# A change to a kernel

A Trainium2 kernel in raw Bass. Each change is traced through the code before it is run; then its result is given, and at the end why.

## The inputs

From the reference program:

~~~python
D_MODEL = 1024
BATCH = 1
SEQ = 256
DEPTH = 2
D_MIX = D_MODEL
HEAD_DIM = 64
A_HEADS = 6
A_DIM = A_HEADS * HEAD_DIM
IDX_HEADS = 4
IDX_DIM = 64
TOPK_MAX = 256
Q_BLOCK = 128
B_HEADS = 6
B_DK = 64
B_DV = 64
B_DIM = B_HEADS * B_DV
HGRN_CHUNK = 64
C_GROUPS = 4
C_DIM = D_MIX - A_DIM - B_DIM
C_GROUP_DIM = C_DIM // C_GROUPS
C_CHUNK = 128
ROPE_THETA = 10000.0
F_DENSE = 2816
N_EXPERTS = 8
TOP_K = 2
F_EXPERT = 3584
N_DENSE = (DEPTH + 1) // 2
N_MOE = DEPTH // 2
EPS = 1e-6
IN_WIDTHS = (A_DIM, HEAD_DIM, HEAD_DIM, IDX_HEADS * IDX_DIM, IDX_DIM, IDX_HEADS, B_HEADS * B_DK, B_HEADS * B_DK, B_HEADS * B_DV, B_HEADS * B_DV, 2 * C_DIM)
IN_DIM = sum(IN_WIDTHS)
N_HEADS = 16
HEAD_DIM_2 = D_MODEL // N_HEADS
HD = N_HEADS * HEAD_DIM_2
ROT_DIM = HEAD_DIM_2 // 4
ROPE_THETA_2 = 500000.0
N_KV_GROUPS = 2
HEADS_PER_GROUP = N_HEADS // N_KV_GROUPS
CMP_LEN = 32
CMP_STRIDE = 16
CMP_HIDDEN = 256
SLC_LEN = 64
SLC_TOPK = 16
WIN = 512
D_FF = 2816
CONV_W = 3
RMS_EPS = 1e-6
def setup_inputs(seed=0):
    out = dict(first_inputs(seed))
    for name, value in second_inputs(seed + 1).items():
        if name != "x":
            out[name + "_2"] = value
    return out
def setup_inputs(seed=0):
    import zlib
    import numpy as np
    out = dict(_drawn_inputs(seed))
    spreads = {}
    factors = {'hgrn_out_norm': 5.776,
     'gmlp_vnorm_g': 6.969,
     'gmlp_vnorm_b': 5.397,
     'gmlp_b_s': 8.0,
     'a_norm_2': 4.771,
     'a_b_f_2': 2.905,
     'a_q_gain_2': 8.0,
     'a_k_gain_2': 7.431,
     'kv_norm_2': 8.0,
     'kc_pe_2': 8.0,
     'vc_pe_2': 62.87,
     'kc_gain_2': 22.422,
     'ks_gain_2': 8.0,
     'kw_gain_2': 8.0,
     'b_norm_2': 8.0,
     'b_b_gate_2': 47.689,
     'b_q_gain_2': 8.0,
     'f_norm_2': 2.732,
     'f_conv_b_2': 5.722}
    for name, (base, spread) in spreads.items():
        noise = np.random.default_rng([zlib.crc32(name.encode()), seed]).standard_normal(out[name].shape)
        drawn = base * np.exp(spread * noise) if base else spread * noise
        out[name] = __import__('jax').numpy.asarray(drawn.astype(out[name].dtype))
    for name, factor in factors.items():
        out[name] = (out[name] * factor).astype(out[name].dtype)
    return out
~~~

## The kernel

This version passes the check below. Parts that the changes do not touch are left out, as marked.

~~~python
from contextlib import ExitStack, contextmanager
import numpy as np
import concourse.bass as bass
from concourse import mybir
F32 = mybir.dt.float32
F32R = mybir.dt.float32r
I32 = mybir.dt.int32
U32 = mybir.dt.uint32
ALU = mybir.AluOpType
ACT = mybir.ActivationFunctionType
AX = mybir.AxisListType
P = 128
D = 1024
KC = D // P
T = 256
TB = T // P
HD = 64
# ... lines 18 to 22 left out
B_HEADS = 6
BD = B_HEADS * HD
# ... lines 25 to 39 left out
LEVELS = 7
AQ, AK, AV, IQ, IK, IW, BQ, BF, BI, BG, CU = 0, 384, 448, 512, 768, 832, 836, 1220, 1604, 1988, 2372
C_ID = 0
# ... lines 43 to 48 left out
C_IOTA = C_INV2 + 8
C_E = C_IOTA + P
C_LM = C_E + (LEVELS + 2) * P
C_END = C_LM + LEVELS * P
AT = [0, P]
def constants():
# ... lines 55 to 69 left out
    for level in range(LEVELS):
# ... lines 71 to 76 left out
        same = p // (2 * m) == f // (2 * m)
        c[:, C_LM + level * P:C_LM + (level + 1) * P] = same & right & (p % (2 * m) < m)
    c[:, C_E + LEVELS * P:C_E + (LEVELS + 1) * P] = p > f
    c[:, C_E + (LEVELS + 1) * P:C_E + (LEVELS + 2) * P] = p <= f
# ... lines 81 to 89 left out
    def got(self, sem, k=1):
        self.waited[sem] = self.waited.get(sem, 0) + k
        return self._value(self.waited[sem], sem)
    def sent(self, sem, k=1):
        self.signalled[sem] = self.signalled.get(sem, 0) + k
        return self._value(self.signalled[sem], sem)
    @contextmanager
    def loop(self, n, rates):
        before = (dict(self.waited), dict(self.signalled))
# ... lines 99 to 107 left out
def build(nc, a, consts, out):
    with ExitStack() as ctx:
        def semaphore(name):
            return ctx.enter_context(nc.semaphore(name))
# ... lines 112 to 154 left out
        heads_tr = semaphore("heads_tr")
        heads_sb = semaphore("heads_sb")
# ... lines 157 to 176 left out
        decay_sum = semaphore("decay_sum")
        decay = semaphore("decay")
# ... lines 179 to 204 left out
        y_free = semaphore("y_free")
        act_ready = semaphore("act_ready")
        cond_tr = semaphore("cond_tr")
        cond_cols = semaphore("cond_cols")
        heads_ready = semaphore("heads_ready")
        idx_scores = semaphore("idx_scores")
# ... lines 211 to 216 stand in the diff
        spatial = semaphore("spatial")
        router_logits = semaphore("router_logits")
        fa_logf_ready = semaphore("fa_logf_ready")
        fa_cumsum = semaphore("fa_cumsum")
        dup_ready = semaphore("dup_ready")
        blk_lo = semaphore("blk_lo")
        cmp_out = semaphore("cmp_out")
        kc_normed = semaphore("kc_normed")
        dve_step = semaphore("dve_step")
# ... lines 226 to 238 left out
        with nc.sbuf_tensor("raw", [P, RAW, SLOT], F32) as raw:
# ... lines 240 to 242 left out
        xT_hi = sb("xT_hi", [P, KC, T], F32R)
        xT_lo = sb("xT_lo", [P, KC, T], F32R)
        aT_hi = sb("aT_hi", [P, NT, T], F32R)
        aT_lo = sb("aT_lo", [P, NT, T], F32R)
        X = sb("X", [P, TB, D])
        Zf = sb("Z", [P, TB * FA_DIM])
        mix = sb("mix", [P, TB, D])
        const = sb("const", [P, C_END])
# ... lines 251 to 253 left out
        ps = ctx.enter_context(nc.psum_tensor("ps", [P, 8, 512], F32))
        ident = const[:, C_ID:C_ID + P]
        ones = const[:, C_M01 + P:C_M01 + 2 * P]
# ... lines 257 to 261 left out
        class Cut:
            def __init__(self, t, at=0):
                self.t, self.at = t, at
            def __call__(self, size_, rows=P, **dims):
                s = self.t[0:rows, self.at:self.at + size_]
                self.at += size_
                assert self.at <= self.t.shape[1], self.at
# ... lines 269 to 283 left out
        posi = small[:, sm.at:sm.at + 3].bitcast(I32)
        sm.at += 3
        top8 = sm(8)
        top_i = small[:, sm.at:sm.at + 8].bitcast(U32)
        sm.at += 8
# ... lines 289 to 295 left out
        overflow = small[:, sm.at:sm.at + 1].bitcast(I32)
        sm.at += 1
# ... lines 298 to 303 left out
        ar = Cut(arena)
        mod = ar(3 * D, m=3)
        a1 = ar.at
        attP = ar(1024)
        attT = ar(1024)
        rope_t = [ar(224) for _ in range(4)]
        headsT = ar(12 * T, n=12)
        idx_rel = ar(1024)
        idx_acc = ar(256)
# ... lines 313 to 320 stand in the diff
        h_t1 = Cut(arena, a1 + 3072)(768, b=2)
        h_t2 = Cut(arena, a1 + 3840)(768, b=2)
        h_kk = Cut(arena, a1 + 4608)(768, b=2)
        h_lb = Cut(arena, a1 + 6144)(768, b=2)
        h_t3 = Cut(arena, a1 + 5376)(768, b=2)
        h_O = Cut(arena, a1)(768, b=2)
        h_sq = Cut(arena, a1 + 768)(768, b=2)
        h_sg = Cut(arena, a1 + 1536)(768, b=2)
        ar.at = a1 + 3072
# ... lines 330 to 333 left out
        ar.at = 0
        kvT = ar(4 * T, n=4, rows=HD)
# ... lines 336 to 338 left out
        b2 = ar.at
# ... lines 340 to 344 left out
        ar.at = b2 + 2048
# ... lines 346 to 349 left out
        ar.at = b2
# ... lines 351 to 354 left out
        ar.at = b2
# ... lines 356 to 358 left out
        peT = ar(16)
        blk32 = ar(480, l=16)
        hidT = ar(60, c=2)
        w2c = ar(256)
        kc_n = ar(128, rows=N_CMP, g=2)
        kc_t = ar(128, rows=N_CMP, g=2)
# ... lines 365 to 370 stand in the diff
        act_f = ar(1024)
        conv_end = b2 + 176 + 512 + 2048
        if conv_end > a1:
            act_g = Cut(arena, conv_end)(1024)
            act_f = Cut(arena, conv_end + 1024)(1024)
        em = Cut(arena, conv_end)
# ... lines 377 to 382 left out
        lb_rows = Cut(arena, a1 + 6912)(768, b=2)
# ... lines 384 to 390 left out
        def rows(w, c0, nk, f0, nf):
            return w[c0 * P:(c0 + nk) * P, f0:f0 + nf].rearrange("(k p) f -> p k f", p=P)
# ... lines 393 to 436 left out
        def _(sp):
# ... lines 438 to 440 left out
            def load(src, nk, nf):
# ... lines 442 to 445 left out
                dst = raw[:, r, 0:nk * nf].rearrange("p (k f) -> p k f", k=nk)
                sp.dma_start(dst, src).then_inc(raw_full[r], 16)
# ... lines 448 to 475 left out
            for name in ORDER:
                if name in SL:
                    for nk, nf, src in SL[name]:
                        load(src, nk, nf)
# ... lines 480 to 503 left out
        def _(pool):
            counts = Counts(pool)
            got, sent = counts.got, counts.sent
            def load(dst, src, sem, **how):
                pool.dma_start(dst, src, **how).then_inc(sem, 16)
# ... lines 509 to 569 left out
        def _(act):
# ... lines 571 to 573 left out
            def split():
# ... lines 575 to 579 left out
                act.activation(w_hi[:, k % HI, 0:LEN[k]], raw[:, r, 0:LEN[k]], ACT.Copy).then_inc(w_hi_ready, 1)
# ... lines 581 to 586 left out
            def experts(to, base):
# ... lines 588 to 592 left out
                def act_high():
                    act.wait_ge(to.act_tr, got(to.act_tr))
                    act.activation(aT_hi[:, :, 0:P], ps[:, 2, :].rearrange("p (j t) -> p j t", j=NT),
                                   ACT.Copy).then_inc(to.act_hi, 1)
                def gathered_high(e):
                    x0 = e % 2 * P
                    act.wait_ge(to.gathered, got(to.gathered))
                    for k in range(2):
                        act.activation(xT_hi[:, 4 * k:4 * k + 4, x0:x0 + P],
                                       ps[:, 6 + k, :].rearrange("p (c t) -> p c t", c=4),
                                       ACT.Copy).then_inc(to.xg_hi_ready, 1)
                def back_columns():
                    act.wait_ge(to.back_tr, got(to.back_tr))
                    act.activation(backT, ps[:, 3, 0:T], ACT.Copy).then_inc(to.back_sb, 1)
                def expert_rows(k):
                    act.wait_ge(w_used, k + 1)
                    act.activation(e_out.rearrange("p (k n) -> p k n", k=2), ps[:, 4:6, :],
                                   ACT.Copy).then_inc(to.out_sb, 1)
# ... lines 611 to 631 left out
            def to_columns():
                for k in range(4):
                    act.wait_ge(tr_psum, got(tr_psum))
                    act.activation(xT_hi[:, 2 * k:2 * k + 2, :],
                                             ps[:, k, :].rearrange("p (k t) -> p k t", k=2), ACT.Copy).then_inc(xT_hi_ready, 1)
            def square_sums(src):
                for b in range(TB):
                    act.activation(H[:, b, :], src[:, b, :], ACT.Square, accum_out=sumsq[:, b:b + 1]).then_inc(sumsq_ready, 1)
# ... lines 640 to 648 left out
            def attend(bufs, T_, sizes):
                def exps(i):
                    nh, W = sizes[i]
                    act.wait_ge(att_centred, got(att_centred))
                    for h in range(nh):
                        s = bufs[i % 2][:, h * 256:h * 256 + W]
                        last = act.activation(s, s, ACT.Exp, bias=negmax[:, i % 2, h:h + 1],
# ... lines 656 to 658 left out
                for i, (nh, W) in enumerate(sizes):
                    if i + 1 < len(sizes):
                        exps(i + 1)
                    kw = min(W, P)
                    n_cols = nh * ((W + P - 1) // P) * P
                    act.wait_ge(att_tr, got(att_tr))
                    for k in range((n_cols + 511) // 512):
                        w = min(512, n_cols - 512 * k)
                        last = act.activation(T_[0:kw, 512 * k:512 * k + w], ps[0:kw, 6 + k, 0:w], ACT.Copy)
                    last.then_inc(att_trcopied, 1)
            def copy_heads(dst, banks, rows_):
                act.wait_ge(heads_tr, got(heads_tr))
                for k, (bank, w) in enumerate(banks):
                    act.activation(dst[0:rows_, 512 * k:512 * k + w], ps[0:rows_, bank, 0:w], ACT.Copy).then_inc(heads_sb, 1)
# ... lines 673 to 676 left out
            def group(base, nt, conv):
                nsl = 2 if nt == NT else 1
                upto(base + 2 * nsl - 1 + HI - 1)
                for j in range(nt):
                    if conv:
                        act.wait_ge(conv_done, got(conv_done))
                        g = cgate[:, j * T:(j + 1) * T]
                    else:
                        act.wait_ge(up_done, got(up_done))
                        g = ps[:, j, 0:T]
                    act.activation(act_g[:, j * T:(j + 1) * T], g, ACT.Silu).then_inc(silu_done, 1)
                    act.wait_ge(act_prod, got(act_prod))
                    act.activation(aT_hi[:, j, :], act_f[:, j * T:(j + 1) * T], ACT.Copy).then_inc(act_hi, 1)
# ... lines 690 to 698 left out
            def cond_columns():
                act.wait_ge(cond_ready, got(cond_ready))
                act.activation(xT_hi[:, 0:4, :].rearrange("p a (b m) -> p (a b) m", b=2),
                                         condT.unsqueeze(2).to_broadcast([P, KC, P]), ACT.Copy).then_inc(cond_hi, 1)
            for l in range(2):
# ... lines 704 to 709 left out
                if l:
                    act.wait_ge(lb_diff, got(lb_diff))
                    act.activation(h_t2[:, :, :], lb_rows, ACT.Exp).then_inc(lb_exp, 1)
# ... lines 713 to 715 left out
                act.activation(h_t1, h_t1, ACT.Exp, scale=-1.0).then_inc(lf_exp, 1)
# ... lines 717 to 719 left out
                if l:
                    act.wait_ge(lf_abs, got(lf_abs))
                    act.activation(h_t1, h_t1, ACT.Exp, scale=-1.0).then_inc(lf_exp, 1)
                    act.wait_ge(lf_exp, sent(lf_exp))
                    act.wait_ge(lf_one, got(lf_one))
                    act.activation(h_t1, h_t1, ACT.Ln).then_inc(lf_ln, 1)
                    act.activation(h_t3[:, 0, :], h_lb[:, 1, :], ACT.Exp).then_inc(lb_comp, 1)
# ... lines 727 to 740 stand in the diff
                act.wait_ge(gelu_uv, sent(gelu_uv))
                root(stat_a[:, 0:12])
                act.wait_ge(ws_tr, got(ws_tr))
                act.activation(wsT.rearrange("p g n -> p (g n)"), ps[:, 0, :], ACT.Copy).then_inc(ws_sb, 1)
                act.activation(bsT, ps[:, 1, 0:4], ACT.Copy).then_inc(ws_sb, 1)
                root(stat_b[:, 0:2])
# ... lines 747 to 753 left out
                else:
                    for b in range(TB):
                        act.wait_ge(gate_diff, got(gate_diff))
                        act.activation(ew[:, 1:2], ew[:, 0:1], ACT.Exp).then_inc(gate_exp, 1)
# ... lines 758 to 779 left out
            act.activation(stat_b, stat_b, ACT.Exp, scale=-1.0).then_inc(lf_exp, 1)
# ... lines 781 to 784 left out
            for hb in range(4):
                act.wait_ge(heads_tr, got(heads_tr))
                for dst, bank in ((qTb, 0), (kTb, 4)):
                    for k in range(2):
                        act.activation(dst[0:66, 512 * k:512 * k + 512], ps[0:66, bank + k, :], ACT.Copy).then_inc(heads_sb, 1)
# ... lines 790 to 792 left out
            def conv_layer(name):
                act.wait_ge(conv_tr, got(conv_tr))
                act.activation(convT, ps[:, 7, 0:176], ACT.Copy).then_inc(conv_sb, 1)
# ... lines 796 to 802 left out
            for n_ in "kv":
                act.wait_ge(raw_tr, got(raw_tr))
                act.activation(rawT, ps[:, 2, :], ACT.Copy).then_inc(raw_sb, 1)
                act.activation(peT, ps[:, 3, 0:16], ACT.Copy).then_inc(raw_sb, 1)
                act.wait_ge(blk_ready, got(blk_ready))
                act.activation(xT_hi[:, 0:2, :].rearrange("p a t -> p (a t)")[:, 0:480],
                                         blk32.rearrange("p l n -> p (l n)"), ACT.Copy).then_inc(blk_hi, 1)
# ... lines 810 to 814 left out
                if n_ == "k":
                    root(stat_a[0:N_CMP, 0:2])
                    act.wait_ge(kc_tr, got(kc_tr))
                    act.activation(kcT[:, :, 0:N_CMP],
                                             ps[0:HD, 7, 0:32].rearrange("p (g n) -> p g n", g=2)[:, :, 0:N_CMP],
                                             ACT.Copy).then_inc(kc_sb, 1)
# ... lines 821 to 826 left out
            for hb in range(4):
                copy_heads(nqT, [(0, 512), (1, 512)], HD)
                attend(nsa_bufs, attT2, [(4, W) for b in range(TB) for W in (N_CMP, (b + 1) * P, (b + 1) * P)])
# ... lines 830 to 833 left out
        def _(pe):
# ... lines 835 to 871 left out
            def to_columns(src):
# ... lines 873 to 880 left out
            def attend(bufs, T_, parts):
                def scores(i):
                    q, k, v, nh, W = parts[i]
# ... lines 884 to 888 left out
                for i, (q, k, v, nh, W) in enumerate(parts):
# ... lines 890 to 898 left out
                    for h in range(nh):
                        for c in range(nch):
                            u = h * nch + c
                            at = h * 256 + c * P
# ... lines 903 to 952 left out
            def experts(to):
                def rows_slot(e, bank, part):
                    x0 = e % 2 * P
                    hi, lo = slot(4)
                    for k in range(4):
                        c = 4 * part + k
                        last = three(ps[:, bank, :], xT_hi[:, c, x0:x0 + P], xT_lo[:, c, x0:x0 + P], hi[:, k, :],
                                     lo[:, k, :], c == 0, c == KC - 1)
                    last.then_inc(w_used, 1)
                def hidden_columns():
                    pe.wait_ge(to.act_rows, got(to.act_rows))
                    for j in range(NT):
                        last = pe.transpose(ps[:, 2, j * P:(j + 1) * P], e_act[:, j * P:(j + 1) * P], ident)
# ... lines 966 to 986 left out
                def back_columns():
                    for b in range(TB):
                        last = pe.transpose(ps[:, 3, b * P:(b + 1) * P], back[:, b, :], ident)
# ... lines 990 to 1031 left out
            pe.transpose(ps[:, 7, 0:KC], cond_rows, ident[0:KC, 0:KC]).then_inc(cond_tr, 1)
            for l in range(2):
# ... lines 1034 to 1040 left out
                for col in [AQ + HD * h for h in range(A_HEADS)] + [AK] + [IQ + HD * h for h in range(IDX_HEADS)] + [IK]:
                    for b in range(TB):
                        last = pe.transpose(ps[0:HD, u // 4, (u % 4) * P:(u % 4 + 1) * P], z[:, b, col:col + HD], ident)
                        u += 1
                last.then_inc(heads_tr, 1)
                pe.wait_ge(heads_sb, got(heads_sb, 6))
                for b in range(TB):
                    W = (b + 1) * P
                    for h in range(IDX_HEADS):
                        last = pe.matmul(ps[:, 2 * b + h // 2, (h % 2) * 256:(h % 2) * 256 + W],
                                         headsT[0:HD, 7 + h, b * P:(b + 1) * P], headsT[0:HD, 11, 0:W],
                                         start=True, stop=True)
                    last.then_inc(idx_scores, 1)
                pe.wait_ge(idx_taken, got(idx_taken))
                attend(att_bufs, attT, [
                    (lambda h, b=b, hb=hb: headsT[0:HD, 3 * hb + h, b * P:(b + 1) * P],
                     lambda h, b=b: headsT[0:HD, 6, 0:(b + 1) * P],
                     lambda h, c: z[:, c, AV:AV + HD], 3, (b + 1) * P)
                    for b in range(TB) for hb in range(2)])
# ... lines 1060 to 1104 stand in the diff
                for g in range(C_GROUPS):
                    pe.transpose(ps[:, 0, g * P:(g + 1) * P], ws[:, g, :], ident)
                pe.transpose(ps[:, 1, 0:4], bs_rows, ident[0:4, 0:4]).then_inc(ws_tr, 1)
                pe.wait_ge(ws_sb, got(ws_sb, 2))
                pe.wait_ge(v_normed, got(v_normed))
                for b in range(TB):
                    for g in range(C_GROUPS):
# ... lines 1112 to 1115 left out
                to_columns(mix)
# ... lines 1117 to 1122 left out
                else:
# ... lines 1124 to 1130 left out
                    tri = const[:, C_E + (LEVELS + 1) * P:C_E + (LEVELS + 2) * P]
# ... lines 1132 to 1150 left out
            tri = const[:, C_E + (LEVELS + 1) * P:C_E + (LEVELS + 2) * P]
# ... lines 1152 to 1155 left out
            for hb in range(4):
                for src, bank in ((qa, 0), (ka, 4)):
                    for h in range(4):
                        for b in range(TB):
                            c = (4 * hb + h) * 66
                            last = pe.transpose(ps[0:66, bank + h // 2, (h % 2) * T + b * P:(h % 2) * T + (b + 1) * P],
                                                src[:, b, c:c + 66], ident)
                last.then_inc(heads_tr, 1)
                pe.wait_ge(heads_sb, got(heads_sb, 4))
                attend(fa_bufs, attT2, [
                    (lambda h, b=b: qTb[0:66, h * T + b * P:h * T + (b + 1) * P],
                     lambda h, b=b: kTb[0:66, h * T:h * T + (b + 1) * P],
                     lambda h, c: z[:, c, 2 * D + (4 * hb + h) * HD:2 * D + (4 * hb + h + 1) * HD], 4, (b + 1) * P)
                    for b in range(TB)])
            to_columns(mix)
            linear("fa_out")
            def conv_layer(l):
                pe.wait_ge(ld_conv, 32 * (l + 1))
                for j in range(4):
                    last = pe.transpose(ps[:, 7, j * 44:(j + 1) * 44], conv_rows[0:44, j, :], ident[0:44, 0:44])
# ... lines 1176 to 1184 left out
            for i, c0 in enumerate((256, 320, 512, 576)):
                for b in range(TB):
                    last = pe.transpose(ps[0:HD, i // 2, (i % 2) * T + b * P:(i % 2) * T + (b + 1) * P],
                                        z[:, b, c0:c0 + HD], ident)
            last.then_inc(heads_tr, 1)
            pe.wait_ge(heads_sb, got(heads_sb, 2))
            for i, name in enumerate("kv"):
                pe.wait_ge(dup_ready, got(dup_ready))
                for g in range(2):
                    for b in range(TB):
                        pe.transpose(ps[:, 2, g * T + b * P:g * T + (b + 1) * P], rawdup[:, b, g * P:(g + 1) * P], ident)
                pe.wait_ge(ld_cmp, 32 * (i + 1))
                pe.transpose(ps[:, 3, 0:16], pe_rows, ident[0:16, 0:16]).then_inc(raw_tr, 1)
# ... lines 1198 to 1219 left out
                if name == "k":
                    pe.wait_ge(kc_normed, got(kc_normed))
                    for g in range(2):
                        last = pe.transpose(ps[0:HD, 7, g * 16:g * 16 + N_CMP], kc_n[:, g, :],
                                            ident[0:N_CMP, 0:N_CMP])
# ... lines 1225 to 1230 left out
            for hb in range(4):
                for h in range(4):
                    for b in range(TB):
                        c = (4 * hb + h) * HD
                        last = pe.transpose(ps[0:HD, h // 2, (h % 2) * T + b * P:(h % 2) * T + (b + 1) * P],
                                            z[:, b, c:c + HD], ident)
                last.then_inc(heads_tr, 1)
                pe.wait_ge(heads_sb, got(heads_sb, 2))
# ... lines 1239 to 1253 left out
        def _(dve):
# ... lines 1255 to 1267 left out
            def step(ins):
                ins.then_inc(dve_step, 1)
                dve.wait_ge(dve_step, sent(dve_step))
            def tt(o, x, y, op):
                step(dve.tensor_tensor(o, x, y, op))
# ... lines 1273 to 1319 left out
            def into_rows(width):
                z = zrows(width)
                def evac(gi, bank, f, nf):
                    step(dve.tensor_copy(z[:, 0, f:f + nf], ps[:, bank, 0:nf]))
                    dve.tensor_copy(z[:, 1, f:f + nf], ps[:, bank + 1, 0:nf]).then_inc(lin_evac, 1)
# ... lines 1325 to 1338 left out
            def ada(name):
# ... lines 1340 to 1348 left out
                def evac(gi, bank, f, nf):
                    dve.tensor_tensor(flat[:, f:f + nf], flat[:, f:f + nf], ps[:, bank, 0:nf], ALU.add).then_inc(lin_evac, 1)
# ... lines 1351 to 1367 left out
            def rope(x, nh, half, cos, sin, tmp, rows_=P):
# ... lines 1369 to 1372 left out
                for o, x_, y in ((t[0], x1, cb), (t[1], x2, sb_), (t[2], x2, cb), (t[3], x1, sb_)):
                    dve.tensor_tensor(o, x_, y, ALU.mult).then_inc(dve_step, 1)
                dve.wait_ge(dve_step, sent(dve_step, 4))
                tt(x1, t[0], t[1], ALU.subtract)
                tt(x2, t[2], t[3], ALU.add)
            def attend(bufs, parts):
                def maxima(i):
                    nh, W, mask, _, _ = parts[i]
                    dve.wait_ge(att_scores, got(att_scores))
                    for h in range(nh):
                        dve.tensor_tensor_reduce(
# ... lines 1384 to 1386 left out
                            accum_out=rowmax[:, i % 2, h:h + 1]).then_inc(dve_step, 1)
                    dve.wait_ge(dve_step, sent(dve_step, nh))
# ... lines 1389 to 1405 left out
            def take_into(dst):
                def take(o, r):
                    nh = r.shape[1]
                    dve.tensor_tensor(dst.rearrange("p (h d) -> p h d", h=nh), o, r.unsqueeze(2).to_broadcast([P, nh, HD]), ALU.mult).then_inc(att_taken, 1)
# ... lines 1410 to 1530 left out
            def head_norm(dst, src, nh, g, rows_=P, sq=None):
                x = src
                t = sq[0:rows_, 0:nh * HD].rearrange("p (h d) -> p h d", h=nh)
                tt(t, x, x, ALU.mult)
                step(dve.tensor_reduce(stat_a[0:rows_, 0:nh], t, AX.X, ALU.add))
                inv_root(stat_a[0:rows_, 0:nh], stat_a[0:rows_, 0:nh], HD)
                tt(dst, x, stat_a[0:rows_, 0:nh].unsqueeze(2).to_broadcast([rows_, nh, HD]), ALU.mult)
                tt(dst, dst, g[0:rows_, :].unsqueeze(1).to_broadcast([rows_, nh, HD]), ALU.mult)
            upto(0)
            step(dve.memset(tick, 0.0))
            dve.wait_ge(ld_const, 16)
            dve.wait_ge(ld_first, 48)
            step(dve.tensor_copy(posf[:, 0:2], posi[:, 0:2]))
            for b in range(TB):
                angles(posf[:, b:b + 1], const[:, C_INV1:C_INV1 + 32], 32, sin1[:, b, :], cos1[:, b, :])
# ... lines 1546 to 1549 left out
            step(dve.tensor_copy(condT, ps[:, 7, 0:KC]))
            dve.wait_ge(ld_x, 16)
            lp_loads = 0
            for l in range(2):
# ... lines 1554 to 1559 left out
                for b in range(TB):
                    for c0, nh in ((AQ, 7), (IQ, 5)):
                        rope(z[:, b, c0:c0 + nh * HD].rearrange("p (h d) -> p h d", h=nh), nh, 32,
# ... lines 1563 to 1565 left out
                for b in range(TB):
                    W = (b + 1) * P
                    dve.wait_ge(idx_scores, got(idx_scores))
                    rel = idx_rel.rearrange("p (h w) -> p h w", h=4)
                    for k in range(2):
                        ts(rel[:, 2 * k:2 * k + 2, 0:W],
                           ps[:, 2 * b + k, :].rearrange("p (h w) -> p h w", h=2)[:, :, 0:W],
# ... lines 1573 to 1576 left out
                    s = idx_acc[:, 0:W]
                    ts(s, rel[:, 0, 0:W], iw_half[:, b, 0:1], ALU.mult)
                    for h in range(1, IDX_HEADS):
                        stt(s, rel[:, h, 0:W], iw_half[:, b, h:h + 1], s, ALU.mult, ALU.add)
                    tt(s, s, const[:, C_M01 + AT[b]:C_M01 + AT[b] + W], ALU.mult)
                    tt(s, s, const[:, C_NEG + AT[b]:C_NEG + AT[b] + W], ALU.add)
                    for _ in range(TOPK // 8):
                        step(dve.max(top8, s))
                        step(dve.match_replace(s, top8, s, GONE))
                    ts(topw[:, 0:W], s, GONE / 2, ALU.is_gt, NEG, ALU.mult)
                    tt(dsa_mask[:, b, 0:W], topw[:, 0:W], const[:, C_NEG + AT[b]:C_NEG + AT[b] + W], ALU.add)
                attend(att_bufs, [(3, (b + 1) * P, dsa_mask[:, b, 0:(b + 1) * P],
                                   take_into(mix[:, b, 192 * hb:192 * hb + 192]), None)
                                  for b in range(TB) for hb in range(2)])
                F = z[:, :, BF:BF + BD]
# ... lines 1592 to 1606 left out
                log_sigmoid(h_LF, F, h_t1)
                if l:
                    lb = h_lb[:, 0:1, :].to_broadcast([P, TB, BD])
                    lcomp = h_lb[:, 1:2, :].to_broadcast([P, TB, BD])
                    tt(h_LF, h_LF, lcomp, ALU.add)
                    tt(h_t2, h_LF, lb, ALU.subtract)
                    tt(h_LF, h_LF, lb, ALU.max)
# ... lines 1614 to 1617 left out
                    dve.wait_ge(lf_one, sent(lf_one))
                    dve.wait_ge(lf_ln, got(lf_ln))
                    tt(h_LF, h_LF, h_t1, ALU.add)
                    dve.wait_ge(lb_comp, got(lb_comp))
                dve.wait_ge(kk_sig, got(kk_sig))
                if l:
                    tt(h_kk, h_kk, h_t3[:, 0:1, :].to_broadcast([P, TB, BD]), ALU.mult)
# ... lines 1625 to 1655 stand in the diff
                beat().then_inc(ws_free, 1)
                dve.wait_ge(ws_free, sent(ws_free))
                tt(h_sq, h_O, h_O, ALU.mult)
                step(dve.tensor_reduce(stat_a[:, 0:12], h_sq.rearrange("p b (h d) -> p (b h) d", d=HD), AX.X, ALU.add))
                inv_root(stat_a[:, 0:12], stat_a[:, 0:12], HD)
                o4 = h_O.rearrange("p b (h d) -> p (b h) d", d=HD)
                tt(o4, o4, stat_a[:, 0:12].unsqueeze(2).to_broadcast([P, 12, HD]), ALU.mult)
                lp_loads += 48
                dve.wait_ge(ld_lp, lp_loads)
                tt(o4, o4, onorm.unsqueeze(1).to_broadcast([P, 12, HD]), ALU.mult)
                dve.wait_ge(gate_silu, got(gate_silu))
                tt(mix[:, :, BD:2 * BD], h_O, h_sg, ALU.mult)
                dve.wait_ge(ld_ws, 32 * (l + 1))
                dve.tensor_tensor(ws, ws, const[:, C_M01:C_M01 + P].unsqueeze(1).to_broadcast([P, 4, P]), ALU.mult).then_inc(ws_masked, 1)
# ... lines 1670 to 1672 left out
                step(dve.tensor_reduce(stat_a[:, 0:2], V, AX.X, ALU.add))
# ... lines 1674 to 1677 left out
                step(dve.tensor_reduce(stat_b[:, 0:2], g_t, AX.X, ALU.add))
# ... lines 1679 to 1681 left out
                dve.tensor_tensor(V, V, vn_b.unsqueeze(1).to_broadcast([P, TB, C_DIM]), ALU.add).then_inc(v_normed, 1)
                dve.wait_ge(v_normed, sent(v_normed))
                dve.wait_ge(spatial, got(spatial))
                for b in range(TB):
                    tt(g_t[:, b, :].rearrange("p (g d) -> p g d", g=4),
                       ps[:, 2 + b, 0:C_DIM].rearrange("p (g d) -> p g d", g=4),
                       bsT.unsqueeze(2).to_broadcast([P, 4, HD]), ALU.add)
                dve.tensor_tensor(mix[:, :, 2 * BD:D], g_t, z[:, :, CU:CU + C_DIM], ALU.mult).then_inc(rows_ready, 1)
# ... lines 1690 to 1704 left out
                else:
                    dve.wait_ge(router_logits, got(router_logits))
                    step(dve.tensor_copy(logits.rearrange("p b e -> p (b e)"), ps[:, 4, 0:16]))
                    iota = const[:, C_IOTA:C_IOTA + 8]
                    for b in range(TB):
                        step(dve.max(top8, logits[:, b, :]))
                        step(dve.max_index(top_i, top8, logits[:, b, :]))
                        step(dve.tensor_copy(top_f, top_i))
# ... lines 1713 to 1716 left out
                        step(dve.reciprocal(ew[:, 2:3], ew[:, 2:3]))
# ... lines 1718 to 1726 left out
                    step(dve.tensor_reduce(most, ps[:, 5, 16:24], AX.X, ALU.max))
                    ts(most, most, float(P), ALU.is_gt)
                    dve.tensor_copy(overflow, most).then_inc(overflow_known, 1)
                    step(dve.memset(acc, 0.0))
                    dve.wait_ge(overflow_known, 1)
                    more_than_128 = dve.value_load(overflow[0:1, 0:1], min_val=0, max_val=1)
                    made = counts.signalled[dve_step]
# ... lines 1734 to 1738 left out
                    added = counts.signalled[dve_step] - made
                    with dve.Else():
                        for sem, total, more in ((w_lo_ready, ROUTED, MOE_SLOTS), (dve_step, made, added)):
# ... lines 1742 to 1764 left out
            step(dve.tensor_copy(posf[:, 0:2], posi[:, 0:2]))
            step(dve.tensor_copy(posf[0:N_CMP, 2:3], posi[0:N_CMP, 2:3]))
            inv2 = const[:, C_INV2:C_INV2 + 8]
# ... lines 1768 to 1778 left out
            tt(fa_logf, z[:, :, 3 * D:FA_DIM], bf_b.unsqueeze(1).to_broadcast([P, TB, HEADS2]), ALU.add)
# ... lines 1780 to 1783 left out
            for src0, dst, g in ((0, qa, qg), (D, ka, kg)):
# ... lines 1785 to 1838 left out
            for i, name in enumerate("kv"):
# ... lines 1840 to 1846 left out
                for s in range(2):
                    part = slice(s * HD, (s + 1) * HD)
                    for g in range(2):
                        src = rawT[part, g * T:(g + 1) * T].rearrange("p (n l s) -> p s l n", l=8, s=2)[:, s, :, :]
# ... lines 1851 to 1882 left out
            dve.tensor_tensor(z[:, :, D:NSA_DIM], z[:, :, D:NSA_DIM], bgate.unsqueeze(1).to_broadcast([P, TB, 3 * HEADS2]), ALU.add).then_inc(bgate_added, 1)
# ... lines 1884 to 1891 left out
            def take_gated(b, hb, kind):
                def take(o, r):
                    g0 = D + kind * HEADS2 + 4 * hb
                    tt(r, r, z[:, b, g0:g0 + 4], ALU.mult)
                    dst = mix[:, b, 256 * hb:256 * hb + 256].rearrange("p (h d) -> p h d", h=4)
                    rb = r.unsqueeze(2).to_broadcast([P, 4, HD])
                    if kind == 0:
                        dve.tensor_tensor(dst, o, rb, ALU.mult).then_inc(att_taken, 1)
# ... lines 1900 to 1947 left out
~~~

## The check

Each version is built for the chip and then run in the instruction-level simulator with its race detector on. The run must end, and the outputs must be finite and agree with the reference within bounds. A version can fail by a data race, a semaphore race, a deadlock, NaN or inf, wrong values, a read of memory that it has not written, or a refusal by the build. The simulator fills memory that was never written with NaN and refuses most reads of bytes that still belong to an earlier tile. The race detector takes semaphore waits and drains, with what follows from them, as order. Queue order serves between TensorE's matmuls and transposes, except in the row-tile case below; on another engine it does not order a compute instruction's write after an earlier compute instruction's read, whatever the distance. It also counts as data races, when nothing orders them, two engines on one PSUM bank and 32-partition quadrant, reads included; two matmuls from different row tiles of one tiling mode into one bank and quadrant; and two Pool instructions in which different Q7 cores both read or both write the same 16 partitions, the cores being counted from each operand's start partition. A wait on an engine's compute instruction covers its earlier compute instructions. Most reads of SBUF or PSUM bytes last written under another tensor's name are refused, padding included.

## Change 1, to the kernel above

~~~diff
--- before.py
+++ after.py
@@ -211,6 +211,8 @@
         rec_rows = semaphore("rec_rows")
         level_prod = semaphore("level_prod")
         weighted = semaphore("weighted")
+        rec_tr = semaphore("rec_tr")
+        rec_cols = semaphore("rec_cols")
         rec_att = semaphore("rec_att")
         ws_masked = semaphore("ws_masked")
         v_normed = semaphore("v_normed")
@@ -313,8 +315,9 @@
         topw = ar(256)
         dsa_mask = ar(512, b=2)
         ar.at = a1
-        h_qT, h_kT = ar(BD // HD * T), ar(BD // HD * T)
-        h_W, h_QW = ar(1536), ar(1536)
+        h_QK = ar(1536)
+        h_W = ar(1536, i=2)
+        ar.at = a1 + 6144
         h_A = ar(1536)
         h_AX = ar(768)
         h_LF = Cut(arena)(768, b=2)
@@ -365,6 +368,11 @@
         kv_sq = ar(512)
         crope = [ar(16, rows=N_CMP) for _ in range(4)]
         krope = [ar(32) for _ in range(4)]
+        def pairs_of(bank):
+            return ps[:, bank:bank + 2, :].rearrange("p k n -> p (k n)")[:, 0:768]
+        def halves(x, level):
+            v = x.rearrange("p (n two m) -> p n two m", two=2, m=1 << level)
+            return v[:, :, 0, :], v[:, :, 1, :]
         att_bufs, fa_bufs, nsa_bufs = (attP, idx_rel), (attP2, fa_sq), (attP2, nq_sq)
         ar.at = a1
         act_g = ar(1024)
@@ -727,14 +735,13 @@
                     act.wait_ge(lb_comp, sent(lb_comp))
                 z = zrows(IN_DIM)
                 act.activation(h_kk, z[:, :, BF:BF + BD], ACT.Sigmoid, scale=-1.0).then_inc(kk_sig, 1)
-                act.wait_ge(heads_tr, got(heads_tr))
-                for k in range(6):
-                    dst = (h_qT if k < 3 else h_kT)[0:HD, 512 * (k % 3):512 * (k % 3) + 512]
-                    act.activation(dst, ps[0:HD, k, :], ACT.Copy).then_inc(heads_sb, 1)
+                act.wait_ge(rec_tr, got(rec_tr))
+                act.activation(h_QK, ps[:, 5:8, :].rearrange("p k n -> p (k n)"), ACT.Copy).then_inc(rec_cols, 1)
                 for level in range(LEVELS + 1):
                     act.wait_ge(decay_sum, got(decay_sum))
-                    act.activation(h_W[0:HD, :].rearrange("p (a n) -> p a n", a=3), ps[0:HD, 0:3, :],
-                                             ACT.Exp).then_inc(decay, 1)
+                    if level >= 2:
+                        act.wait_ge(level_prod, (LEVELS + 2) * l + level)
+                    act.activation(h_W[:, level % 2, :], pairs_of(2 * (level % 2)), ACT.Exp).then_inc(decay, 1)
                 act.wait_ge(o_out, got(o_out))
                 act.activation(h_sg, z[:, :, BG:BG + BD], ACT.Silu).then_inc(gate_silu, 1)
                 act.activation(z[:, :, CU:CU + 2 * C_DIM], z[:, :, CU:CU + 2 * C_DIM], ACT.Gelu).then_inc(gelu_uv, 1)
@@ -1060,45 +1067,58 @@
                 pe.wait_ge(rec_rows, got(rec_rows))
                 u = 0
                 for src, c0 in ((z, BQ), (h_kk, 0)):
+                    for c in range(c0, c0 + BD, P):
+                        for b in range(TB):
+                            last = pe.transpose(ps[:, 5 + u // 4, (u % 4) * P:(u % 4 + 1) * P], src[:, b, c:c + P], ident)
+                            u += 1
+                last.then_inc(rec_tr, 1)
+                def decays(level):
+                    for u in range(6):
+                        b = u % 2
+                        e = C_E + (level + (b if level == LEVELS else 0)) * P
+                        last = pe.matmul(ps[:, 2 * (level % 2) + u // 4, (u % 4) * P:(u % 4 + 1) * P],
+                                         h_LF[:, b, u // 2 * P:(u // 2 + 1) * P], const[:, e:e + P],
+                                         start=True, stop=True)
+                    last.then_inc(decay_sum, 1)
+                def of_head(x, h):
+                    return x[h % 2 * HD:h % 2 * HD + HD]
+                def products(level):
+                    W = h_W[:, level % 2, :]
+                    bank = 4 + 2 * (level % 2)
                     for h in range(B_HEADS):
+                        w = of_head(W[:, h // 2 * T:(h // 2 + 1) * T], h)
+                        if level == LEVELS:
+                            last = pe.matmul(ps[:, bank + h % 2, h // 2 * P:(h // 2 + 1) * P], w[:, 0:P], w[:, P:T],
+                                             start=True, stop=True)
+                            continue
                         for b in range(TB):
-                            last = pe.transpose(ps[0:HD, u // 4, (u % 4) * P:(u % 4 + 1) * P],
-                                                src[:, b, c0 + h * HD:c0 + (h + 1) * HD], ident)
-                            u += 1
-                last.then_inc(heads_tr, 1)
-                pe.wait_ge(heads_sb, got(heads_sb, 6))
-                def cut3(t, h, b):
-                    return t[0:HD, (h * TB + b) * P:(h * TB + b + 1) * P]
-                def products(kt, qt):
-                    for h in range(B_HEADS):
-                        for b in range(TB):
-                            u = h * TB + b
-                            last = pe.matmul(ps[:, 3 + u // 4, (u % 4) * P:(u % 4 + 1) * P], cut3(kt, h, b),
-                                             cut3(qt, h, b), start=True, stop=True)
+                            u = h // 2 * TB + b
+                            x = w[:, b * P:(b + 1) * P]
+                            last = pe.matmul(ps[:, bank + h % 2, u * HD:(u + 1) * HD], x, halves(x, level)[1],
+                                             start=True, stop=True)
                     last.then_inc(level_prod, 1)
-                products(h_kT, h_qT)
+                decays(0)
+                decays(1)
+                pe.wait_ge(rec_cols, got(rec_cols))
+                for h in range(B_HEADS):
+                    for b in range(TB):
+                        u = h // 2 * TB + b
+                        c = u * P
+                        last = pe.matmul(ps[:, 4 + h % 2 * 2 + u // 4, (u % 4) * P:(u % 4 + 1) * P],
+                                         of_head(h_QK[:, 768 + c:768 + c + P], h), of_head(h_QK[:, c:c + P], h),
+                                         start=True, stop=True)
+                last.then_inc(level_prod, 1)
                 for level in range(LEVELS + 1):
-                    for h in range(B_HEADS):
-                        for b in range(TB):
-                            u = h * TB + b
-                            e = C_E + (level + (b if level == LEVELS else 0)) * P
-                            last = pe.matmul(ps[0:HD, u // 4, (u % 4) * P:(u % 4 + 1) * P],
-                                             h_LF[:, b, h * HD:(h + 1) * HD], const[:, e:e + P], start=True, stop=True)
-                    last.then_inc(decay_sum, 1)
-                    pe.wait_ge(weighted, got(weighted))
-                    if level < LEVELS:
-                        products(h_W, h_QW)
-                    else:
-                        for h in range(B_HEADS):
-                            last = pe.matmul(ps[:, 3 + h // 4, (h % 4) * P:(h % 4 + 1) * P], cut3(h_W, h, 0),
-                                             cut3(h_QW, h, 1), start=True, stop=True)
-                        last.then_inc(level_prod, 1)
+                    pe.wait_ge(weighted, got(weighted, 2))
+                    products(level)
+                    if level + 2 <= LEVELS:
+                        decays(level + 2)
                 pe.wait_ge(rec_att, got(rec_att))
                 for h in range(B_HEADS):
                     v = [z[:, b, BI + h * HD:BI + (h + 1) * HD] for b in range(TB)]
-                    A = [h_A[:, (h * TB + b) * P:(h * TB + b + 1) * P] for b in range(TB)]
+                    A = [h_A[:, (h % 2 * 6 + h // 2 * TB + b) * P:][:, 0:P] for b in range(TB)]
                     pe.matmul(ps[:, 6, h * HD:(h + 1) * HD], A[0], v[0], start=True, stop=True)
-                    pe.matmul(ps[:, 7, h * HD:(h + 1) * HD], h_AX[:, h * P:(h + 1) * P], v[0], start=True, stop=False)
+                    pe.matmul(ps[:, 7, h * HD:(h + 1) * HD], h_AX[:, (h % 2 * 3 + h // 2) * P:][:, 0:P], v[0], start=True, stop=False)
                     last = pe.matmul(ps[:, 7, h * HD:(h + 1) * HD], A[1], v[1], start=False, stop=True)
                 last.then_inc(o_out, 1)
                 pe.wait_ge(ws_masked, got(ws_masked))
@@ -1625,31 +1645,39 @@
                 beat().then_inc(rec_rows, 1)
                 dve.wait_ge(rec_rows, sent(rec_rows))
                 got(heads_sb, 6)
-                dve.wait_ge(heads_sb, got(heads_sb, 6))
-                hs = mix[:, 0, BD:BD + 512]
+                dve.wait_ge(rec_cols, got(rec_cols))
                 dve.wait_ge(level_prod, got(level_prod))
-                for k in range(3):
-                    tt(h_A[:, 512 * k:512 * k + 512].rearrange("p (n t) -> p n t", n=4),
-                       ps[:, 3 + k, :].rearrange("p (n t) -> p n t", n=4),
-                       ident.unsqueeze(1).to_broadcast([P, 4, P]), ALU.mult)
+                odd = ps[:, 4:8, :].rearrange("p (a k) n -> p a (k n)", a=2)[:, :, 0:768]
+                for a_ in range(2):
+                    tt(h_A[:, 768 * a_:768 * a_ + 768].rearrange("p (n t) -> p n t", n=6),
+                       odd[:, a_, :].rearrange("p (n t) -> p n t", n=6),
+                       ident.unsqueeze(1).to_broadcast([P, 6, P]), ALU.mult)
+                def weigh(level):
+                    dve.wait_ge(decay, got(decay))
+                    w = halves(h_W[:, level % 2, :], level)
+                    k, q = halves(h_QK[:, 768:1536], level)[0], halves(h_QK[:, 0:768], level)[1]
+                    dve.tensor_tensor(w[0], k, w[0], ALU.mult).then_inc(weighted, 1)
+                    dve.tensor_tensor(w[1], q, w[1], ALU.mult).then_inc(weighted, 1)
+                def place_level(level):
+                    dve.wait_ge(level_prod, got(level_prod))
+                    found = ps[:, 4 + 2 * (level % 2):6 + 2 * (level % 2), 0:384]
+                    if level == LEVELS:
+                        dve.tensor_copy(h_AX.rearrange("p (a n) -> p a n", a=2), found).then_inc(rec_att, 1)
+                        dve.wait_ge(rec_att, sent(rec_att))
+                        return
+                    m = 1 << level
+                    n = P // (2 * m)
+                    mask = halves(const[:, C_LM + level * P:C_LM + (level + 1) * P], level)[1].bitcast(I32)
+                    for a_ in range(2):
+                        dst = halves(h_A[:, 768 * a_:768 * a_ + 768], level)[1].rearrange("p (u n) m -> p u n m", u=6)
+                        dve.copy_predicated(dst, mask.unsqueeze(1).to_broadcast([P, 6, n, m]),
+                                            found[:, a_, :].rearrange("p (u n m) -> p u n m", u=6, m=m)).then_inc(dve_step, 1)
+                    dve.wait_ge(dve_step, sent(dve_step, 2))
+                weigh(0)
                 for level in range(LEVELS + 1):
-                    dve.wait_ge(decay, got(decay))
-                    w = h_W[0:HD, :]
-                    tt(h_QW[0:HD, :], h_qT[0:HD, :], w, ALU.mult)
-                    dve.tensor_tensor(w, h_kT[0:HD, :], w, ALU.mult).then_inc(weighted, 1)
-                    dve.wait_ge(weighted, sent(weighted))
-                    dve.wait_ge(level_prod, got(level_prod))
                     if level < LEVELS:
-                        m = const[:, C_LM + level * P:C_LM + (level + 1) * P]
-                        for k in range(3):
-                            t = hs.rearrange("p (n t) -> p n t", n=4)
-                            tt(t, ps[:, 3 + k, :].rearrange("p (n t) -> p n t", n=4),
-                               m.unsqueeze(1).to_broadcast([P, 4, P]), ALU.mult)
-                            tt(h_A[:, 512 * k:512 * k + 512], h_A[:, 512 * k:512 * k + 512], hs, ALU.add)
-                    else:
-                        step(dve.tensor_copy(h_AX[:, 0:512], ps[:, 3, :]))
-                        dve.tensor_copy(h_AX[:, 512:768], ps[:, 4, 0:256]).then_inc(rec_att, 1)
-                        dve.wait_ge(rec_att, sent(rec_att))
+                        weigh(level + 1)
+                    place_level(level)
                 dve.wait_ge(o_out, got(o_out))
                 for b in range(TB):
                     step(dve.tensor_copy(h_O[:, b, :], ps[:, 6 + b, 0:BD]))
~~~

### Trace

**1. The hunks, in order.**
- Semaphores `rec_tr` and `rec_cols` are added.
- Arena: `h_QK` is a1+0..1536 and `h_W` (i=2) is a1+1536..4608. `ar.at` is reset to a1+6144, so `h_A` and `h_AX` follow there.
- Helpers `pairs_of` (768 columns over two banks) and `halves` are added.
- ScalarE: one copy of banks 5:8 into `h_QK`, then eight exps into alternating `h_W` slots, with an absolute wait on `level_prod`.
- TensorE: paired-head transposes to banks 5-7, decays in banks 0-3, products in banks 4-7, and new indices into `h_A` and `h_AX`.
- VectorE: diagonal from banks 4-7, `weigh`, and `place_level` with `copy_predicated`. The scratch `hs` in `mix` goes.

**2. Arena bytes.** The old four buffers took 4 × 1536 = 6144, so `h_A` stays at 6144..7680 and `h_AX` at 7680..8448. Does the second `h_W` slot (3072..4608) hit live data? `h_t1` (3072..3840) and `h_t2` (3840..4608) lie there. Their users finish before `beat().then_inc(rec_rows, 1)`: the VectorE steps wait, and the ScalarE results are waited by VectorE (`lf_ln`). The exps come after `decay_sum`, which TensorE sends after its `rec_rows` wait. `h_kk` at 4608..5376 now overlaps nothing new. `h_lb` under `h_A` is read by ScalarE, closed by `dve.wait_ge(lb_comp, ...)`.

**3. Transposes.** `u` runs 0..5 for q and 6..11 for k. Pair j, block b of q lands at column (2j+b)·128, and k sits 768 further on. The three banks hold exactly 1536 columns, all written. Head h occupies partitions (h%2)·64 onward, matching `of_head`. Earlier users of banks 5-7 are the attention stages. ScalarE's copies from 6+k feed matmuls whose results VectorE takes before `rec_rows`.

**4. Decays.** `decays(0)` writes banks 0 and 1 (512 + 256 columns), and `decays(1)` writes 2 and 3. `pairs_of(2 * (level % 2))` reads exactly those 768. Level 7 uses matrix 7 for b=0 (`p > f`) and 8 for b=1 (`p <= f`), in banks 2 and 3. `decays(2)` overwrites banks 0-1 after `weighted` >= 2, which follows `decay` >= 1, so the exp's read is over. The same chain serves each later level.

**5. ScalarE's absolute wait.** `level_prod` gets 1 for the diagonal and 8 for the levels, nine per layer = `LEVELS + 2`. At level 2, l=0, the value is 2: `products(0)` is done, so slot 0 is free. At level 7 the value 7 means `products(5)` is done (1+6). For l=1, level 2 waits 11 = 9+2. All increments are TensorE's, in order. VectorE's own use of the slot precedes the products through `weighted`.

**6. Removed waits.** Six `heads_sb` increments and one `heads_tr` go from each layer. TensorE drops its second `got(heads_sb, 6)` and ScalarE its second `got(heads_tr)`. VectorE keeps one bare `got(heads_sb, 6)` for the attention stage and loses the waiting one. The counts stay at six per layer, so later `copy_heads` values agree. `rec_tr` and `rec_cols` get one increment each per layer, taken once by each waiter.

**7. Row tiles.** Even heads contract over partitions 0-63 and odd ones over 64-127, which are two row tiles. Do they share a bank? Diagonal: even heads use 4 and 5, odd ones 6 and 7. Levels: even heads use `bank`, odd `bank+1`. Within a phase they never share. Across phases, bank 5 has even-head diagonal products, then odd-head `products(0)`. VectorE waits for the diagonal's `level_prod`, multiplies with stepped `tt`, and only then runs `weigh(0)`. TensorE's `pe.wait_ge(weighted, got(weighted, 2))` therefore orders them. Bank 6 passes from odd to even heads at level 1, covered by the same chain. The Trainium skill's TensorE page says matmuls complete in program order, so the increment on the last head covers all the others.

**8. Reads of the product banks.** VectorE's order is weigh(0), weigh(1), place(0), weigh(2), place(1) and so on. `products(1)` into 6-7 can run while place(0) reads 4-5: different banks. `products(2)` into 4-5 needs `weighted` = 6, from weigh(2), issued after place(0) closed with `dve.wait_ge(dve_step, sent(dve_step, 2))`. At the end `products(7)` needs weigh(7), after place(5) on banks 6-7. The output matmuls into 6 and 7 wait for `rec_att`, set by the copy that read them.

**9. Deadlock?** weigh(k+1) needs exp(k+1), which needs `decays(k+1)` and `products(k-1)`. These need `weighted` for k-1, already sent. The first two decays are issued before TensorE waits for `rec_cols`, and ScalarE copies first, needing only `rec_tr`. No cycle appears.

**10. Arithmetic of a level.** `w[0]` is k·decay at left positions, `w[1]` is q·decay at right ones. Level 0: 384 pairs with m=1. Level 6: 6 pairs with m=64. Level 7: m=128, 3 pairs, left = block 0, right = block 1. The two multiplies touch disjoint elements, so needing no wait between them is sound. The matmul uses all 128 of x as rows and the 64 right positions as columns. Rows at right positions hold q·q values, finite, and the mask `same & right & (p % (2 * m) < m)` rejects them.

**11. Placement.** `dst`, mask and `found` are all [P, 6, 64/m, m], with three free dimensions at most. `found` reads columns 0:384 of each bank, exactly six pieces of 64. Does overwriting equal the old add? The diagonal step leaves zeros off the diagonal in all 1536 columns, and level masks are disjoint, so yes. A float 1.0 bitcast to int32 is non-zero and 0.0 is zero. One input is in PSUM and one in SBUF, both start at partition 0, and the output is fp32 in SBUF.

**12. Final indices.** The diagonal puts head h, block b at (h%2·6 + h//2·2 + b)·128, as `A` reads. `h_AX` has (h%2·3 + h//2)·128, as its matmul reads. For h=5: `h_A` starts at 1280 and 1408, `h_AX` at 640, all inside.

**13. Legality.** The moving operand is [64, n, m] against an output of [128, 64]. The element counts agree at 64. Whether the builder wants equal rank is not visible in printed lines; the access patterns themselves are legal. Operands at partition 64 with K=64 lie on a permitted row position, and both operands share it.

**14. Later reuse.** `h_sg` (a1+1536) is written after `o_out`, and `h_O` over `h_QK` after VectorE's last weigh. Spatial banks 2-3 were last read by the level 7 exp, which precedes `weighted` and so `rec_att`.

**15. Weighing.** No fault was found. The riskiest new access is the reuse of product banks by the opposite row tile while VectorE reads them. It is closed by the `weighted` wait of 2 per level together with VectorE waiting for the diagonal's `level_prod` and finishing its stepped `tt` before weigh(0). Residual doubt lies in the builder's view of the multi-dimensional moving operand and mask. The forecast is a pass.

Verdict before the run: it passes the check (chance of passing: 83 in 100).

### Result

The version passed the check. It also gave the right result on a Trainium2 chip.

## Why change 1 passed

A near version failed with a data race:

~~~text
PsumBankConflict: PSUM bank conflict (core 0): PE WRITE(ps) and the earlier PE WRITE(ps) both use PSUM bank 4, partitions 0-31, and nothing orders them: the earlier instruction is PE instruction #555 and engine PE is only synchronized with PE instructions through #541. PSUM collision: two Tensor Engine matmuls from different row tiles (stationary operands at SBUF partitions 0 and 64, tiling mode 64x128) write the same PSUM bank quadrant (partitions 0-127 and 0-127) without ordering. The PE array runs different row tiles of one tiling mode concurrently; on trn2 this is NRT error 1004 (PSUM_COLLISION) at 4 or more fp32 columns per matmul and silently wrong sums at 1-2 columns.
[cut]
~~~

From that version to this one (the hunks that bear on the fault; 4 others are left out):

~~~diff
--- before.py
+++ after.py
@@ -1089,11 +1089,11 @@
                         w = of_head(W[:, h // 2 * T:(h // 2 + 1) * T], h)
                         if level == LEVELS:
-                            last = pe.matmul(ps[:, bank + h // 4, h % 4 * P:(h % 4 + 1) * P], w[:, 0:P], w[:, P:T],
+                            last = pe.matmul(ps[:, bank + h % 2, h // 2 * P:(h // 2 + 1) * P], w[:, 0:P], w[:, P:T],
                                              start=True, stop=True)
                             continue
                         for b in range(TB):
-                            u = h * TB + b
+                            u = h // 2 * TB + b
                             x = w[:, b * P:(b + 1) * P]
-                            last = pe.matmul(ps[:, bank + u // 8, u % 8 * HD:(u % 8 + 1) * HD], x, halves(x, level)[1],
+                            last = pe.matmul(ps[:, bank + h % 2, u * HD:(u + 1) * HD], x, halves(x, level)[1],
                                              start=True, stop=True)
                     last.then_inc(level_prod, 1)
@@ -1103,7 +1103,7 @@
                 for h in range(B_HEADS):
                     for b in range(TB):
-                        u = h * TB + b
-                        c = (h // 2 * TB + b) * P
-                        last = pe.matmul(ps[:, 4 + u // 4, (u % 4) * P:(u % 4 + 1) * P],
+                        u = h // 2 * TB + b
+                        c = u * P
+                        last = pe.matmul(ps[:, 4 + h % 2 * 2 + u // 4, (u % 4) * P:(u % 4 + 1) * P],
                                          of_head(h_QK[:, 768 + c:768 + c + P], h), of_head(h_QK[:, c:c + P], h),
                                          start=True, stop=True)
~~~

The easiest place to break was the bank choice for the paired heads. `of_head` puts even heads at partitions 0-63 and odd heads at 64-127, so the matmuls of adjacent heads use different row tiles. TensorE queue order does not serve across row tiles of one tiling mode in one bank and quadrant; that rule is in the check, the message and the skill's PSUM page.

In the near version `u = h * TB + b` with `ps[:, 4 + u // 4, ...]` put heads 0 and 1 both in bank 4. Its message names bank 4 and stationary operands at partitions 0 and 64. The pair is likely the diagonal products of heads 0 and 1. The `rec_cols` wait covers the transposes, likely up to #541, and the twelve decay matmuls then come before head 0. `bank + u // 8` also mixed heads 0 to 3 in one bank at each level.

Here `4 + h % 2 * 2 + u // 4` gives even heads banks 4-5 and odd heads 6-7, and `bank + h % 2` keeps the levels apart. Between phases bank 5 goes from even to odd heads and bank 6 from odd to even. `pe.wait_ge(weighted, got(weighted, 2))` orders those, because VectorE has first waited on `level_prod` and finished its read. `h_A`, `h_AX` and the placement follow the new layout.

The trace in hindsight. The forecast was right. Step 7 decided it: it separated the two row tiles within the diagonal and within each level, then closed the change of parity in banks 5 and 6. Step 8 closed the VectorE reads; its `weighted` = 6 for `products(2)` recounts as three `weigh` calls of two increments. Step 5's nine `level_prod` increments per layer and step 12's offsets 1280, 1408 and 640 also recount. Steps 1 and 2 are false on one point. The size given to `ar` is the total, as in `mod = ar(3 * D, m=3)`, so `ar(1536, i=2)` gives two slots of 768, and `h_W` is a1+1536..3072, not a1+1536..4608. Its second slot is 2304..3072 and does not touch `h_t1` or `h_t2`, so the overlap that step 2 argues away does not exist; the forecast is unaffected.

The result settles step 13's doubt about a [64, n, m] moving operand, and the mask operand in step 15. Steps 2, 3 and 14 rested partly on left-out lines, for the earlier users of the arena and the banks.

To carry over. When heads are packed in pairs so that matmuls contract over partitions 0-63 and 64-127, check that no bank and quadrant receives both row tiles of one tiling mode without a semaphore chain or an explicit drain between them, inside one phase and from one phase to the next.
